# A change to a kernel

A Trainium2 kernel in raw Bass. Each change is traced through the code before it is run; then its result is given, and at the end why.

## The inputs

From the reference program:

~~~python
D_MODEL = 1024
BATCH = 1
SEQ = 256
DEPTH = 1
HEAD_DIM = 64
N_HEADS_A = 8
N_KV_A = 2
GQA_GROUP = N_HEADS_A // N_KV_A
N_HEADS_B = 8
WIDTH_A = N_HEADS_A * HEAD_DIM
WIDTH_B = N_HEADS_B * HEAD_DIM
KV_WIDTH_A = N_KV_A * HEAD_DIM
IN_WIDTH = WIDTH_A + 2 * KV_WIDTH_A + 3 * WIDTH_B
D_FF = 2816
CONV_WIDTH = 3
GRID_W = 64
ROPE_THETA = 10000.0
ROPE_AXIS_DIM = HEAD_DIM // 2
Q_BLOCK = 128
DIL_BLOCK = 64
DILATED_PATTERNS = ((128, 1), (512, 4), (2048, 16))
NORM_EPS = 1e-6
NEG_INF = -1e30
DEPTH_2 = 2
CTX_LEN = 256
ATT_HEADS = 8
ATT_HEAD_DIM = 64
ATT_QK_DIM = ATT_HEADS * 2 * ATT_HEAD_DIM
ATT_V_DIM = ATT_HEADS * 2 * ATT_HEAD_DIM
ROPE_BASE = 10000.0
ROPE_PAIRS = ATT_HEAD_DIM // 4
SSD_D_INNER = 2 * D_MODEL
SSD_HEAD_DIM = 64
SSD_HEADS = SSD_D_INNER // SSD_HEAD_DIM
SSD_GROUPS = 8
SSD_STATE = 128
SSD_CONV = 5
SSD_CHUNK = 128
SSD_CONV_DIM = SSD_D_INNER + 2 * SSD_GROUPS * SSD_STATE
D_FF_2 = 4 * D_MODEL
N_BRANCH = 2
N_MOD = 6
_drawn_inputs = setup_inputs
def setup_inputs(seed=0):
    out = dict(first_inputs(seed))
    for name, value in second_inputs(seed + 1).items():
        if name != "x":
            out[name + "_2"] = value
    return out
def setup_inputs(seed=0):
    import zlib
    import numpy as np
    out = dict(_drawn_inputs(seed))
    spreads = {}
    factors = {'conv_b': 4.52,
     'norm_mix_g_2': 4.553,
     'conv_b_2': 8.0,
     'ssd_d_2': 8.0,
     'ssd_norm_g_2': 7.683,
     'lambda_q1_2': 4.79,
     'lambda_k1_2': 8.0,
     'lambda_q2_2': 8.0,
     'lambda_k2_2': 8.0,
     'attn_subln_g_2': 8.0}
    for name, (base, spread) in spreads.items():
        noise = np.random.default_rng([zlib.crc32(name.encode()), seed]).standard_normal(out[name].shape)
        drawn = base * np.exp(spread * noise) if base else spread * noise
        out[name] = __import__('jax').numpy.asarray(drawn.astype(out[name].dtype))
    for name, factor in factors.items():
        out[name] = (out[name] * factor).astype(out[name].dtype)
    return out
~~~

## The kernel

This version passes the check below. Parts that the changes do not touch are left out, as marked.

~~~python
from contextlib import ExitStack, contextmanager
import numpy as np
import concourse.bass as bass
from concourse import mybir
F32 = mybir.dt.float32
F32R = mybir.dt.float32r
ALU = mybir.AluOpType
ACT = mybir.ActivationFunctionType
AX = mybir.AxisListType
P = 128
SEQ = 256
T = 2 * SEQ
D = 1024
KT = D // P
LT = SEQ // P
# ... lines 16 to 24 left out
GROUPS = 8
# ... lines 26 to 30 left out
YT = SSD_IN // P
N_MOD = 48
SLOTS = 4
SLAB = 2048
C_Z, C_X, C_B, C_C, C_DT, C_GA, C_GS = 3072, 5120, 7168, 8192, 9216, 9280, 10304
def shape_constants():
# ... lines 37 to 49 left out
    col = np.tile(np.arange(64, dtype=np.float32), 4)
# ... lines 51 to 70 left out
    def skip(self, sem, k=1):
        self.n[sem.name] = self.n.get(sem.name, 0) + k
# ... lines 73 to 77 left out
    def made(self, sem, k=1):
        self.skip(sem, k)
        return sem, k
    def need(self, sem, k=1):
        self.skip(sem, k)
        return sem, self.value(sem)
# ... lines 84 to 97 left out
def two_blocks(nc, a, const, out):
    with ExitStack() as ctx:
        def sb(name, shape):
            return ctx.enter_context(nc.sbuf_tensor(name, shape, F32))
        def sem(name):
            return ctx.enter_context(nc.semaphore(name))
# ... lines 104 to 106 left out
        AT, n_work = {}, 0
        with ExitStack() as plain:
            def work(name, *shape):
# ... lines 110 to 112 left out
                return plain.enter_context(nc.sbuf_tensor(name, [P, *shape], F32))
            xT = work("xT", KT, T)
            hT = work("hT", KT, T)
            ring = work("ring", SLOTS, SLAB)
            big1 = work("big1", 8192)
            big2 = work("big2", 8192)
            mid_v = work("mid_v", 4096)
            mid_o = work("mid_o", 4096)
            mid_a = work("mid_a", 4096)
        R = ctx.enter_context(nc.sbuf_tensor("rounded", [P, n_work], F32R))
        def view(buf, at, *dims):
            n = int(np.prod(dims))
            flat = buf[:, at:at + n]
            if len(dims) == 1:
                return flat
            if len(dims) == 2:
                return flat.rearrange("p (a b) -> p a b", a=dims[0])
            return flat.rearrange("p (a b c) -> p a b c", a=dims[0], b=dims[1])
# ... lines 131 to 164 left out
        def col(name, j=0):
            return V[:, rows[name] + j:rows[name] + j + 1]
# ... lines 167 to 206 left out
        tile_ready = sem("tile_ready")
        act_freed = sem("act_freed")
        dve_freed = sem("dve_freed")
        turned = sem("turned")
        turned_freed = sem("turned_freed")
# ... lines 212 to 215 left out
        squares, mean_sq, rms_ready, scaled = map(sem, ("squares", "mean_sq", "rms_ready", "scaled"))
# ... lines 217 to 235 left out
        split_ready = sem("split_ready")
        round_ready = sem("round_ready")
        hi_ready = sem("hi_ready")
        lo_ready = sem("lo_ready")
# ... lines 240 to 247 left out
        slab_loaded, slab_freed, slab_used, first_slab, up_slabs = [], [], [], {}, []
# ... lines 249 to 268 left out
        raw1 = view(big1, 0, 14, SEQ)
        sq1 = view(big2, 18 * SEQ, 14, SEQ)
        v1 = view(mid_v, 0, LT, 640)
        rot1 = view(big1, 14 * SEQ, 3, 2 * SEQ)
        o1 = view(mid_o, 0, LT, D)
        mix1 = view(mid_a, 0, KT, SEQ)
        cv1 = view(big2, 0, 2, 2, SEQ)
        qT = [view(big1, 0, KT, T), view(big1, 0, KT, SEQ)]
        kT = view(big1, KT * T, KT, T)
        v2 = view(mid_v, 0, TT, D)
# ... lines 279 to 281 left out
        prob = view(big2, 0, 2, 2 * T)
        amat = view(big2, 4 * T, 2, T)
        amatT = view(big2, 6 * T, 2, T)
        atmp = view(big2, 8 * T, 2, T)
        yg = [view(big2, 0, YT, T), view(big2, 0, YT, SEQ)]
        merged = [view(mid_a, 0, KT, T), view(mid_a, 0, KT, SEQ)]
        gs = xT
        x_back = [view(big2, KT * T, KT, T), view(big2, KT * T, KT, SEQ)]
        y_diag = view(K, 9 * P, TT, P)
        def slabs_at(*names):
            return [AT[name] + n * SLAB for name in names for n in range(2)]
        mix_at = [slabs_at("big2"), [AT["mid_a"] + SLAB, AT["big1"] + SLAB] + slabs_at("big2")]
        first_q = [slabs_at("mid_v"), [AT["mid_a"] + SLAB, AT["mid_a"]]]
        gate_at = [slabs_at("big2"), [AT["big1"] + 2 * SLAB, AT["mid_v"]] + slabs_at("big2")]
# ... lines 296 to 301 stand in the diff
        att_hi, att_lo = by_layer("big1", KT), by_layer("big1", KT, KT * T)
        EARLY_Y = [5, 8]
        def places(*spans):
            return [AT[name] + at for name, first, end, step in spans for at in range(first, end, step)]
        y_hi_at = [places(("big1", 1536, 2560, T), ("big1", 6656, 8192, T), ("big1", 0, 1536, T), ("big1", 2560, 6656, T)),
                   places(("big1", 1536, 2560, SEQ), ("big1", 6656, 7680, SEQ), ("big1", 0, 1536, SEQ), ("big1", 2560, 3072, SEQ))]
        y_lo_at = [places(("mid_a", 0, 2048, T), ("mid_v", 3072, 3584, T), ("mid_a", 2048, 4096, T), ("mid_v", 0, 3072, T),
                          ("mid_v", 3584, 4096, T)),
                   places(("mid_a", 2048, 4096, SEQ), ("mid_a", 0, 2048, SEQ))]
        def y_hi(l, f):
            return view(R, y_hi_at[l][f], T if l == 0 else SEQ)
        def y_lo(l, f):
            return view(R, y_lo_at[l][f], T if l == 0 else SEQ)
        hs_hi, hs_lo = view(R, AT["mid_o"], KT, T), view(R, AT["hT"], KT, T)
        def half_hi(s):
            return AT["ring"] + s * SLAB + SLAB // 2
        def group_hi(s, q):
            return half_hi(s) if q < 2 else AT["xT"] + (q - 2) * SLAB
        back = [view(mid_o, 0, KT, T), view(mid_o, 0, KT, SEQ)]
        merged_hi, merged_lo = by_layer("hT", KT), by_layer("mid_o", KT)
        hm_hi = [view(R, AT["mid_v"], KT, T), view(R, AT["mid_v"], KT, SEQ)]
        hm_lo = view(R, AT["hT"], KT, T)
        ffn_hi, ffn_lo = view(R, AT["big1"], FFT, SEQ), view(R, AT["big2"] + 8 * SEQ, FFT, SEQ)
        up_at = slabs_at("mid_o") + [AT["mid_a"]]
        up_rest_at = [AT["mid_a"] + SLAB, AT["mid_v"] + SLAB, AT["big1"] + 3 * SLAB]
        down_at = [AT["mid_o"] + SLAB, AT["mid_a"], AT["mid_a"] + SLAB, AT["mid_o"]]
        last_gate = nc.dram_tensor("last_gate", (KT, P), F32, kind="Internal").ap()
        last_x, res = view(mid_v, SLAB, LT, D), view(mid_v, 0, LT, D)
# ... lines 330 to 374 left out
        def _(sp):
            c = Counts(sp)
            done = slab_freed
            loaded = [0] * SLOTS
            total = [0]
            def booked(freed_at, n=1, used_at=None):
                s = len(done) % SLOTS
                loaded[s] += 16 * n
                slab_loaded.append((slot_loaded[s], loaded[s]))
                done.append(freed_at)
                slab_used.append(used_at or freed_at)
# ... lines 386 to 389 left out
            def freed(slab):
                if slab >= SLOTS:
                    sp.wait_ge(*done[slab - SLOTS])
# ... lines 393 to 408 left out
            def slabs(n, kt, width, src, tiles_done, body=SLOTS, parts=None):
                parts = parts or (lambda s, j: [(slot(s, kt, width), src(j))])
# ... lines 411 to 414 left out
                if turns >= 3:
                    slope = tiles_done(2 * body) - tiles_done(body)
                    s0 = len(done) - body
                    with sp.Fori(1, turns) as i:
                        for q in range(body):
                            s = (s0 + q) % SLOTS
                            sp.wait_ge(tile_ready, i * slope + (total[0] + tiles_done(body + q - SLOTS + 1) - slope))
                            for dst, part in parts(s, i * body + q):
                                sp.dma_start(dst, part).then_inc(slot_loaded[s], 16)
                    for j in range(body, body * turns):
                        booked((tile_ready, total[0] + tiles_done(j + 1)), len(parts(0, 0)))
                    for j in range(body * turns, n):
                        load(lambda s: parts(s, j), tiles_done(j + 1))
                total[0] += tiles_done(n)
# ... lines 429 to 436 left out
                    sp.dma_start(vstage[r % P:r % P + 1, r // P, e * HD:(e + 1) * HD],
                                 a[name].rearrange("(a b) -> a b", a=1)).then_inc(vec_loaded, 16)
            sp.dma_start(xin[:, LT:TT, :], a["ctx_2"][0].rearrange("(t p) d -> p t d", p=P)).then_inc(ctx_loaded, 16)
            slabs(1, KT, 256, None, lambda j: 2 * j, parts=lambda s, j: [
                (slot(s, KT, 256)[:, :, n * HD:(n + 1) * HD], w_in[:, :, 512 + HD * (n // 2):576 + HD * (n // 2)])
# ... lines 442 to 449 stand in the diff
                s = len(done) % SLOTS
                freed(len(done))
                for e in range(2):
                    c0 = j * P + e * D_FF
                    sp.dma_start(slot(s, KT, 256)[:, :, e * P:(e + 1) * P], w_up[:, :, c0:c0 + P]).then_inc(slot_loaded[s], 16)
                booked((split_ready, j + 1), 2, (tile_ready, total[0] + 2 * (j + 1)))
            total[0] += 2 * FFT
            halves = FFT // 2
            first_slab["down"] = len(done)
            for n in range(KT):
                slabs(2, halves, P, lambda j: w_down[:, halves * j:halves * (j + 1), n * P:(n + 1) * P],
                      lambda j: (j + 1) // 2)
            for l in range(LAYERS):
                wi = of_layer("w_in_2", l)
                first_slab["q", l] = len(done)
# ... lines 465 to 470 left out
                first_slab["attn_o", l] = len(done)
# ... lines 472 to 474 left out
                after = [1, 2, 4, per_group]
# ... lines 476 to 484 left out
                s0 = len(done)
# ... lines 486 to 488 left out
                with sp.Fori(1, GROUPS) as g:
                    for q in range(4):
                        s = (s0 + q) % SLOTS
                        sp.wait_ge(tile_ready, g * per_group + (total[0] + after[q] - per_group))
# ... lines 493 to 538 left out
        def _(pe):
            c = Counts(pe)
            slab, tile, bank4, fences = [0], [0], [0], [0]
# ... lines 542 to 570 left out
            def mod_rows_of(n):
                w = slot(weights(), 2, D).rearrange("p k (t g q) -> p k t g q", g=4, q=32)
                done, kk = divmod(n, 4)
                if kk == 0 and done > 1:
                    pe.wait_ge(mod_copied, done - 1)
# ... lines 576 to 581 left out
            splits = [0]
            def split_weights(hi_at, lo_at, kt, width, k, place=None):
                s, n = slab[0] % SLOTS, splits[0]
                hi_at = hi_at if place is None else [place]
# ... lines 586 to 588 left out
                pe.wait_ge(*c.need(split_ready))
                return part_of_slab(hi_at, n, kt, width), part_of_slab(lo_at, n, kt, width) if lo_at else lo_slab(s, kt, width)
            def to_features(n, rhs, cols, freed, kt=KT, width=256, halves=1, loads=1, body=None,
                            rest=None, hi_at=None, lo_at=None, after=None, row_ready=None, first_at=(None, None), aside=4, first_rows=None,
                            begin=True, end=True, held=None, last_rows=None):
# ... lines 594 to 596 left out
                body = body or SLOTS * halves
                def work(j, i):
# ... lines 599 to 604 left out
                    for m in range(per_slab):
# ... lines 606 to 620 left out
                        if half == halves - 1:
                            mm.then_inc(*c.made(tile_ready))
# ... lines 623 to 625 left out
                def side_by_side():
# ... lines 627 to 630 left out
                    parts = []
                    for k in range(kt):
                        row_ready()
                        for m, b in enumerate(banks):
# ... lines 635 to 640 left out
                            if k == kt - 1:
                                mm.then_inc(*c.made(tile_ready))
# ... lines 643 to 657 left out
            def to_tokens(n, width, n_tok, freed, parts=None, hi_at=None, after=None):
                def work(j, i):
                    if parts:
                        w_hi, w_lo = split_weights(hi_at, None, KT, width, 16)
                        passes = [(parts[0], w_hi), (parts[0], w_lo), (parts[1], w_hi)]
                    else:
                        passes = [(hT, slot(weights(), KT, width))]
                    for t in range(n_tok):
                        b = tile[0] % 4
                        ring_wait(freed)
                        for k in range(KT):
                            for n_pass, (x, w) in enumerate(passes):
                                mm = pe.matmul(PS[:, b, 0:width], x[:, k, t * P:(t + 1) * P], w[:, k, :],
                                               start=(k == 0 and n_pass == 0),
                                               stop=(k == KT - 1 and n_pass == len(passes) - 1))
                        mm.then_inc(*c.made(tile_ready))
                        tile[0] += 1
                        if after:
                            after(j * n_tok + t)
                bodies(n, SLOTS, work, [(tile_ready, SLOTS * n_tok), (freed, SLOTS * n_tok)]
                       + [(q, 16) for q in slot_loaded] + [(split_ready, SLOTS)] * (parts is not None))
# ... lines 679 to 713 left out
            def one_behind(sq, cols, halves=1, first=1):
                def after(n):
                    k, half = divmod(n, halves)
                    if k >= first and half == halves - 1:
                        for done in range(0 if k == first else k - 1, k):
                            mean_square(done, sq, cols)
                return after
            def rows(n=1):
                return lambda: pe.wait_ge(*c.need(lo_ready, n))
            def turn_begin():
                c.skip(turned_freed, -4)
            def turn_end():
                pe.wait_ge(*c.need(turned_freed, 4))
            def turn(parts):
                b = 4 + bank4[0] % 4
                bank4[0] += 1
                ring_wait(turned_freed)
# ... lines 731 to 749 left out
            lat = lambda k: hT[:, k, 0:SEQ]
# ... lines 751 to 756 left out
            to_features(2, lat, SEQ, act_freed, first_rows=lambda: pe.wait_ge(*c.need(scaled)), end=False)
# ... lines 758 to 762 left out
            n_left = [min(P, n_rows - n * P) for n in range(n_stage)]
            for b in range(V_TURNS):
                turn([vstage[0:n_left[n], n, :] for n in range(4 * b, min(4 * b + 4, n_stage))])
            to_features(1, lat, SEQ, act_freed, loads=4, begin=False, end=False)
            to_tokens(1, 128, LT, act_freed)
            turn_end()
# ... lines 769 to 785 stand in the diff
                kind, hp, q = UNITS1[u]
                if u == UNITS1.index(("B", 0, 0)):
                    pe.wait_ge(*c.need(head_normed, 8))
                if u >= 2:
                    pe.wait_ge(*c.need(p_ready))
                for e in range(2):
# ... lines 792 to 837 left out
            bank4[0] = 0
            turn_begin()
            for f in range(KT):
                if f == 3:
                    pe.wait_ge(*c.need(o_done))
                if f == KT // 2:
# ... lines 844 to 852 stand in the diff
                        rest=lambda k: hm_lo[:, k, 0:SEQ], hi_at=up_at, lo_at=up_rest_at, end=False)
            splits[0] = 0
            def last_chunks(k):
                if k >= FFT - 2:
                    sem, freed_first = c.sofar(dve_freed)
                    pe.wait_ge(sem, freed_first + 1 + 2 * (k - (FFT - 2)))
            to_features(2 * KT, lambda k: ffn_hi[:, k, :], SEQ, dve_freed, kt=FFT // 2, width=P, halves=2, body=2 * KT,
                        rest=lambda k: ffn_lo[:, k, :], hi_at=down_at, after=one_behind(hT, T, 2),
                        begin=False, last_rows=last_chunks)
            for l in range(LAYERS):
                if l == 0:
                    mean_square(KT - 1, hT, T, (1, 1, 7))
                else:
                    mean_of_sums(hT, (3, 1, 7))
                c.skip(scaled, 2 * KT)
                n_half = 2 if l == 0 else 1
                q_cols = n_half * SEQ
                in_parts = dict(rest=lambda k: h_lo[:, k, 0:q_cols], hi_at=mix_at[l])
                hi = lambda k: h_hi[:, k, 0:q_cols]
                to_features(4, hi, q_cols, act_freed, row_ready=rows(), first_at=first_q[l], end=False, **in_parts)
                to_features(4, lambda k: h_hi[:, k, :], T, act_freed, rest=lambda k: h_lo[:, k, :], hi_at=mix_at[l],
                            begin=False, end=False)
# ... lines 875 to 943 left out
                to_features(4, lambda k: att_hi[l][:, k, :], q_cols, dve_freed, rest=lambda k: att_lo[l][:, k, :],
                            hi_at=mix_at[l], after=decay_sums, begin=False)
# ... lines 946 to 953 left out
                def product(n, parts=range(2), begins=False):
# ... lines 955 to 957 left out
                    if parts[0] == 0:
                        if n not in (3, 5):
                            c.skip(slot_loaded[s], 32 if q == 2 else 16)
                            pe.wait_ge(*c.need(split_ready))
# ... lines 962 to 965 left out
                        elif n in gate_before and not begins:
                            pe.wait_ge(*c.need(dve_freed))
                    width = P if q < 2 else 256
                    w_hi, w_lo = view(R, group_hi(s, q), KT, width), lo_slab(s, KT, width)
                    if n < 4:
                        m, cols = (P, q_cols) if n == 3 else (0, T)
                        for k in range(KT):
                            if begins and n == 0:
                                pe.wait_ge(*c.need(lo_ready))
# ... lines 975 to 987 left out
                    if n < 4 or parts[-1] == 1:
                        mm.then_inc(*c.made(tile_ready))
# ... lines 990 to 1068 left out
                def skip_gate(j, rows=range(KT)):
                    s, b = (s0 + j) % SLOTS, gate_bank(l, j)
                    if rows[0] == 0:
                        c.skip(slot_loaded[s], 16)
                        pe.wait_ge(*c.need(split_ready))
                        if j >= 3:
                            pe.wait_ge(*c.need(act_freed))
                        elif j == 0:
                            wait_silu(4 - l)
                        elif l == 0 or j == 2:
                            pe.wait_ge(*c.need(dve_freed))
# ... lines 1080 to 1084 left out
                    if rows[-1] == KT - 1:
                        mm.then_inc(*c.made(tile_ready))
# ... lines 1087 to 1115 left out
                pe.wait_ge(*c.need(act_freed, 3))
                to_features(KT, lambda k: y_hi(l, k), q_cols, dve_freed, kt=YT, width=P,
                            rest=lambda k: y_lo(l, k), hi_at=gate_at[l], body=KT, end=False, last_rows=lambda k: pe.wait_ge(*c.need(lo_ready)))
                c.skip(gated, KT)
                to_features(4, lambda k: merged_hi[l][:, k, :], q_cols, dve_freed, rest=lambda k: merged_lo[l][:, k, :],
                            hi_at=gate_at[l], row_ready=rows(), aside=2, begin=False, after=one_behind(out_sq[l], q_cols, first=2) if l else None)
# ... lines 1122 to 1130 left out
                def last_hidden(n):
                    def wait(k):
                        if k == 0 or k >= n - 3:
                            pe.wait_ge(*c.need(lo_ready))
                    return wait
                if l == 0:
                    for half in range(2):
                        begun = first_row if half == 0 else dict(held=dve_freed, body=HIDT // 4)
                        to_features(HIDT // 4, h_of, T, lo_ready, end=False, **h_parts, **begun)
                        to_features(KT, hid_of, T, dve_freed, kt=YT, width=P, body=KT, end=half == 1,
                                    last_rows=last_hidden(YT), **hid_parts)
                else:
# ... lines 1143 to 1148 left out
                    for n in range(2):
                        for kk in range(OUT_SLABS):
                            w_hi, w_lo = split_weights(mlp_at[l], None, OUT_KT, 512, 16)
                            for t in range(LT):
                                if n == 0 and kk == 0:
                                    pe.wait_ge(*c.need(lo_ready))
                                elif n == 0 and kk == OUT_SLABS - 1 and t == 0:
                                    pe.wait_ge(*c.need(lo_ready, 2))
# ... lines 1157 to 1163 left out
                                if kk == OUT_SLABS - 1:
                                    mm.then_inc(*c.made(tile_ready))
# ... lines 1166 to 1169 left out
        def _(act):
            c = Counts(act)
            tile, bank4, fences = [0], [2], [0]
# ... lines 1173 to 1181 left out
            def square_of_tile(k, sq, cols):
                act.wait_ge(*c.need(dve_freed))
# ... lines 1184 to 1186 left out
            def round_first(slabs, n, at):
                act.wait_ge(*slab_loaded[slabs[n]])
                act.activation(view(R, at[n], SLAB), ring[:, slabs[n] % SLOTS, :], ACT.Copy).then_inc(*c.made(round_ready))
            def unload(dst, cols, func=ACT.Copy, scale=1.0):
                b = tile[0] % 4
                tile[0] += 1
                act.wait_ge(*c.need(tile_ready))
                act.activation(dst, PS[:, b:b + 1, 0:cols], func, scale=scale).then_inc(*c.made(act_freed))
# ... lines 1195 to 1198 left out
            def round_part(n, at, slab, size=SLAB):
                act.activation(view(R, at[n % len(at)], size), ring[:, slab % SLOTS, 0:size], ACT.Copy)\
                    .then_inc(*c.made(round_ready))
            def round_slab(slabs, n, at, size=SLAB):
                if n >= len(slabs):
                    return
                act.wait_ge(*slab_loaded[slabs[n]])
                if n >= len(at):
                    act.wait_ge(*slab_used[slabs[n - len(at)]])
                round_part(n, at, slabs[n], size)
            def passed(n):
                c.skip(tile_ready, n)
                tile[0] += n
            def turned_to(dst, n, gain=None, freed=turned_freed):
                b = 4 + bank4[0] % 4
                bank4[0] += 1
                act.wait_ge(*c.need(turned))
                if gain is None:
                    act.activation(dst, PS[:, b, 0:n], ACT.Copy).then_inc(*c.made(freed))
                else:
                    act.activation(dst, PS[:, b, 0:n], ACT.Copy, scale=gain).then_inc(*c.made(freed))
            act.wait_ge(*c.need(vec_ready))
            act.activation(spare[:, 0:1], eps[:, 0:1], ACT.Sqrt)
            for t in range(LT):
                act.wait_ge(x_loaded[t], 16)
                act.activation(x_squares[:, t, :], xin[:, t, :], ACT.Square, accum_out=x_sums[:, t:t + 1])\
                    .then_inc(*c.made(act_step))
            act.wait_ge(*c.sofar(act_step))
# ... lines 1227 to 1233 stand in the diff
                act.wait_ge(small_loaded, 16 * 9 * LAYERS)
                act.activation(neg_a[:, :, :], head_in[:, :, 64:128], ACT.Exp).then_inc(*c.made(lam_exp))
                act.wait_ge(turned_freed, SETUP_TURNS)
                for e, name in enumerate(("c_2", "c_ctx_2")):
                    act.activation(craw[:, :, e], V[:, rows[name]:rows[name] + KT], ACT.Copy).then_inc(*c.made(act_step))
                act.wait_ge(*c.sofar(act_step))
                act.activation(ctan[:, :, :], craw[:, :, :], ACT.Tanh, scale=0.5).then_inc(*c.made(cond_tanh))
            def unload_head(j):
                b = tile[0] % 4
                tile[0] += 1
                act.wait_ge(*c.need(tile_ready))
                act.activation(sq1[:, j, :], PS[:, b, 0:SEQ], ACT.Square).then_inc(*c.made(head_sq))
                act.activation(raw1[:, j, :], PS[:, b, 0:SEQ], ACT.Copy).then_inc(*c.made(act_freed))
            def head_roots(n):
# ... lines 1248 to 1253 stand in the diff
            for j in range(4, 6):
# ... lines 1255 to 1264 stand in the diff
            for n in range(4, 7):
                head_roots(n)
            for t in range(LT):
                unload(v1[:, t:t + 1, P + 256:P + 512], 256)
            def exp1(u):
# ... lines 1270 to 1278 left out
            def weightsT(u, n):
# ... lines 1280 to 1282 left out
                act.activation(amatT[:, u % 2, 0:n], PS[:, 6, 0:n], ACT.Copy).then_inc(*c.made(at_ready))
            def squares_of_half(t, e):
                act.activation(view(big1, 5120, 512), o1[:, t, e * 512:(e + 1) * 512], ACT.Square,
# ... lines 1286 to 1302 left out
            c.skip(a_ready, 2)
            c.skip(o_ready, 2)
            for t in range(LT):
                act.wait_ge(o_done, n_u - LT + 1 + t)
                squares_of_half(t, 1)
            c.skip(o_done, n_u)
# ... lines 1309 to 1330 stand in the diff
                    b = (tile0 + 2 * j + e) % 4
                    act.wait_ge(*c.need(tile_ready))
                    act.activation(cv1[:, j % 2, e, :], PS[:, b, 0:SEQ], ACT.Identity, scale=col("conv_w", 44 + 22 * e + j),
                                   bias=col("conv_b", 22 * e + j)).then_inc(*c.made(conv_mid))
                round_slab(ups, 3 + j, up_at)
                if j >= FFT - 2:
                    round_slab(downs, j - (FFT - 2), down_at, down_words)
# ... lines 1338 to 1344 left out
            c.skip(dve_freed, 2 * FFT)
            for n in range(2, len(downs)):
                round_slab(downs, n, down_at, down_words)
                if n >= 5 and n % 2:
                    square_of_tile((n - 5) // 2, hT, T)
            passed(KT)
            for l in range(LAYERS):
# ... lines 1352 to 1354 left out
                s0 = first_slab["q", l]
                a0 = first_slab["attn_o", l]
# ... lines 1357 to 1371 left out
                for k in range(KT):
                    halves_of = [slice(e * SEQ, (e + 1) * SEQ) for e in range(2)]
                    act.wait_ge(*c.need(scaled, 2))
# ... lines 1375 to 1378 left out
                    ins.then_inc(*c.made(hi_ready))
# ... lines 1380 to 1445 left out
                def round_of_group(g, q):
# ... lines 1447 to 1449 left out
                    act.activation(view(R, group_hi(s, q), words), ring[:, s, 0:words], ACT.Copy).then_inc(*c.made(round_ready))
# ... lines 1451 to 1454 left out
                for k in range(KT // 2):
                    act.activation(hs_hi[:, k, :], hT[:, k, :], ACT.Copy).then_inc(*c.made(hi_ready))
                act.wait_ge(*c.need(dt_one))
                act.activation(dtx[4][:, :, :], dtx[3][:, :, :], ACT.Ln).then_inc(*c.made(dt_ln))
                for k in range(KT // 2, KT):
                    act.activation(hs_hi[:, k, :], hT[:, k, :], ACT.Copy).then_inc(*c.made(hi_ready))
# ... lines 1461 to 1465 left out
                for t in range(TT):
# ... lines 1467 to 1473 left out
                    if t == 0:
                        act.wait_ge(*c.need(dve_freed, KT // 2))
# ... lines 1476 to 1480 left out
                act.wait_ge(*c.need(dve_freed, KT // 2))
# ... lines 1482 to 1490 left out
                def middle(g, p, j):
                    act.wait_ge(*c.need(tile_ready))
# ... lines 1493 to 1500 left out
                def gate_of_z(p, b):
                    act.wait_ge(*c.need(tile_ready))
# ... lines 1503 to 1545 left out
                def round_of_gate(j):
                    s = (g0 + j) % SLOTS
                    act.wait_ge(*slab_loaded[g0 + j])
                    act.activation(view(R, half_hi(s), SLAB // 2), ring[:, s, 0:SLAB // 2], ACT.Copy).then_inc(*c.made(round_ready))
                def skip_gate(j):
                    act.wait_ge(*c.need(tile_ready))
                    act.activation(gs[:, j, 0:q_cols], PS[:, gate_bank(l, j), 0:q_cols], ACT.Tanh, scale=0.5).then_inc(*c.made(act_freed))
                def turn_of(g, p, last=None, first=False):
                    after = g + 1 < GROUPS
# ... lines 1555 to 1601 left out
                def gained(tiles):
                    for f in tiles:
                        act.activation(y_hi(l, f), yg[l][:, f, :], ACT.Copy, scale=col("ssd_norm_g_2", l * YT + f))\
                            .then_inc(*c.made(hi_ready))
# ... lines 1606 to 1658 left out
                def rests_done(n):
                    act.wait_ge(lo_ready, rests_before + n)
# ... lines 1661 to 1696 left out
                for k in range(KT):
                    act.wait_ge(*c.need(gated))
                    act.activation(merged_hi[l][:, k, :], back[l][:, k, :], ACT.Copy).then_inc(*c.made(hi_ready))
# ... lines 1700 to 1712 left out
                for k in range(KT):
                    act.wait_ge(*c.need(scaled, halves))
                    for e in range(halves):
                        r = slice(e * SEQ, (e + 1) * SEQ)
                        act.activation(hm_hi[l][:, k, r], PS[:, 5 + k % 3, r], ACT.Identity, bias=mod[:, 24 + k, e:e + 1])\
                            .then_inc(*c.made(hi_ready))
# ... lines 1719 to 1721 left out
                def square(n):
# ... lines 1723 to 1727 left out
                    act.activation(hid_hi[l][:, n:n + 1, :], PS[:, b:b + 1, 0:q_cols], ACT.Copy).then_inc(*c.made(hi_ready))
# ... lines 1729 to 1757 left out
            for t in range(LT):
# ... lines 1759 to 1767 left out
                act.activation(res[:, t, 0:512], res[:, t, 0:512], ACT.Copy, scale=s_inv[:, t:t + 1]).then_inc(*c.made(out_ready))
# ... lines 1769 to 1771 left out
        def _(dve):
# ... lines 1773 to 1778 left out
            def settle(sem=None):
                dve.wait_ge(*c.sofar(sem or dve_step))
# ... lines 1781 to 1786 left out
            def norm(gain, cols, rest=None):
# ... lines 1788 to 1797 left out
                for k in range(KT):
                    if rest and k >= 3:
                        dve.wait_ge(*taken[k - 3])
                    for e in range(-(-cols // SEQ)):
                        r = slice(e * SEQ, (e + 1) * SEQ)
                        dst = PS[:, 5 + k % 3, r] if rest else hT[:, k, r]
                        dve.scalar_tensor_tensor(out=dst, in0=xT[:, k, r], scalar=gain(k, e), in1=rstd[:, r],
                                                 op0=ALU.mult, op1=ALU.mult).then_inc(*c.made(scaled))
# ... lines 1806 to 1813 left out
            def next_tile():
                b = tile[0] % 4
                tile[0] += 1
                dve.wait_ge(*c.need(tile_ready))
# ... lines 1818 to 1830 left out
            bank4 = [2 + KT]
            def rest_of_turned(lo, hi, gain, n):
                b = 4 + bank4[0] % 4
                bank4[0] += 1
                dve.wait_ge(*c.need(hi_ready))
                dve.scalar_tensor_tensor(out=lo, in0=PS[:, b, 0:n], scalar=gain, in1=hi, op0=ALU.mult, op1=ALU.subtract)\
                    .then_inc(*c.made(turned_freed))
            def rest_of(lo, x, hi):
                dve.wait_ge(*c.need(hi_ready))
                dve.tensor_tensor(lo, x, hi, ALU.subtract).then_inc(*c.made(lo_ready))
            def copy_mods(n):
                done, kk = divmod(n, 4)
                dve.wait_ge(*c.need(mod_ready))
                if kk == 3:
                    m0 = 8 * (done % (N_MOD // 8))
                    turned_rows = mod_rows[:, done % 2, :]
                    dve.transpose(turned_rows, PS[:, 4 + done % 2, 0:256]).then_inc(*c.made(mod_copied))
# ... lines 1848 to 1861 left out
            def from_turn(dst, n, parts=1):
# ... lines 1863 to 1866 left out
                dve.tensor_copy(dst, src.rearrange("p (a b) -> p a b", a=parts) if parts > 1 else src)\
                    .then_inc(*c.made(turned_freed))
# ... lines 1869 to 1871 left out
            settle(turned_freed)
            dve.wait_ge(const_loaded, 16)
            dve.wait_ge(*c.need(rms_ready))
            step(dve.reciprocal(x_rstd, x_rms))
            settle()
            for t in range(LT):
                dve.tensor_scalar(x_diag[:, t, :], ident, x_rstd[:, t:t + 1], None, ALU.mult).then_inc(*c.made(rms_diag))
            dve.wait_ge(*c.need(rms_spread))
# ... lines 1880 to 1885 stand in the diff
                    pr = view(big1, 14 * SEQ + (2 * l + n) * HD, HD)
                    step(dve.tensor_tensor(pr, lam_in[:, l, 2 * n, :], lam_in[:, l, 2 * n + 1, :], ALU.mult))
                    settle()
                    ins = dve.reduce_sum(lam_s[:, 2 * l + n:2 * l + n + 1], pr, AX.X)
                    if l == LAYERS - 1 and n == 1:
# ... lines 1891 to 2009 left out
                    settle(a_ready)
                if u in (3, 5):
                    norm_head(12 + (u - 3) // 2)
                if u - 2 in mods_of[0]:
                    copy_mods(mods_of[0][u - 2])
# ... lines 2015 to 2020 stand in the diff
            norm(lambda k, e: col("norm2_g", k), SEQ,
                 lambda k: rest_of(hm_lo[:, k, 0:SEQ], PS[:, 5 + k % 3, 0:SEQ], hm_hi[1][:, k, :]))
            tile0 = tile[0]
            for j in range(FFT):
                for e in range(2):
                    b = (tile0 + 2 * j + e) % 4
                    dve.wait_ge(*c.need(conv_mid))
                    c.skip(tile_ready)
                    cv = cv1[:, j % 2, e, :]
                    step(dve.scalar_tensor_tensor(out=cv[:, 1:SEQ], in0=PS[:, b, 0:SEQ - 1], scalar=col("conv_w", 22 * e + j),
                                                  in1=cv[:, 1:SEQ], op0=ALU.mult, op1=ALU.add))
                    settle()
                    dve.scalar_tensor_tensor(out=cv[:, 0:SEQ - 1], in0=PS[:, b, 1:SEQ], scalar=col("conv_w", 88 + 22 * e + j),
# ... lines 2034 to 2039 left out
                dve.tensor_tensor(PS[:, bv, 0:SEQ], PS[:, bg, 0:SEQ], cv1[:, j % 2, 1, :], ALU.mult).then_inc(*c.made(dve_freed))
                settle()
                settle(dve_freed)
                dve.tensor_tensor(ffn_lo[:, n, :], PS[:, bv:bv + 1, 0:SEQ], ffn_hi[:, n, :], ALU.subtract)\
                    .then_inc(*c.made(dve_freed))
# ... lines 2045 to 2051 left out
            for k in range(KT):
                b = next_tile()
                dve.tensor_tensor(xT[:, k, 0:SEQ], xT[:, k, 0:SEQ], PS[:, b, 0:SEQ], ALU.add).then_inc(*c.made(dve_freed))
            for l in range(LAYERS):
# ... lines 2056 to 2058 left out
                def rest_of_mix(k):
                    dve.wait_ge(*c.need(hi_ready))
# ... lines 2061 to 2064 left out
                    ins.then_inc(*c.made(lo_ready))
# ... lines 2066 to 2127 left out
                for t in range(TT):
                    b = next_tile()
                    dve.tensor_tensor(dtx[0][:, t, :], PS[:, b, 0:64], head_in[:, l, 0:64], ALU.add).then_inc(*c.made(dve_freed))
# ... lines 2131 to 2153 left out
                dve.wait_ge(act_freed, act_total(l, 1))
                def merge(n):
                    b = next_tile()
                    h = merged[l][:, n:n + 1, :]
                    dve.scalar_tensor_tensor(out=h, in0=h, scalar=1.0, in1=PS[:, b:b + 1, 0:q_cols], op0=ALU.add,
                                             op1=ALU.mult).then_inc(*c.made(dve_freed))
# ... lines 2160 to 2202 left out
                def gate_of_z(p, b):
# ... lines 2204 to 2206 left out
                    dve.scalar_tensor_tensor(out=h, in0=h, scalar=1.0, in1=PS[:, (4 + b) % 3, :], op0=ALU.add, op1=ALU.mult)\
                        .then_inc(*c.made(dve_freed))
# ... lines 2209 to 2248 left out
                def rest_of_y(tiles):
                    for f in tiles:
                        if f == YT - 2:
                            dve.wait_ge(*c.need(sq_added, 2 * GROUPS - 1))
                        dve.wait_ge(*c.need(hi_ready))
                        dve.scalar_tensor_tensor(out=y_lo(l, f), in0=yg[l][:, f, :], scalar=col("ssd_norm_g_2", l * YT + f),
                                                 in1=y_hi(l, f), op0=ALU.mult, op1=ALU.subtract).then_inc(*c.made(lo_ready))
# ... lines 2256 to 2297 left out
                dve.wait_ge(act_freed, act_total(l, 2))
# ... lines 2299 to 2305 left out
                for k in range(KT):
# ... lines 2307 to 2309 left out
                    dve.tensor_tensor(g, g, PS[:, b, 0:q_cols], ALU.mult).then_inc(*c.made(dve_freed))
# ... lines 2311 to 2315 left out
                def add_gated(gate_of, src=xT, sq=None):
                    for k in range(KT):
                        b = next_tile()
                        for e in range(halves):
# ... lines 2320 to 2322 left out
                            if e == halves - 1:
                                ins.then_inc(*c.made(dve_freed))
# ... lines 2325 to 2327 left out
                def rest_of_mlp(k):
                    dve.wait_ge(*c.need(hi_ready, halves))
                    for e in range(halves):
                        r = slice(e * SEQ, (e + 1) * SEQ)
                        dve.scalar_tensor_tensor(out=hm_lo[:, k, r], in0=PS[:, 5 + k % 3, r], scalar=mod[:, 24 + k, e:e + 1],
                                                 in1=hm_hi[l][:, k, r], op0=ALU.add, op1=ALU.subtract)\
                            .then_inc(*c.made(lo_ready))
# ... lines 2335 to 2340 left out
                def rest_of_hidden(n, b):
                    dve.wait_ge(*c.need(hi_ready))
                    dve.tensor_tensor(hid_lo[l][:, n, :], PS[:, b, 0:q_cols], hid_hi[l][:, n, :], ALU.subtract)\
                        .then_inc(*c.made(lo_ready))
# ... lines 2345 to 2386 left out
        def _(pool):
# ... lines 2388 to 2406 left out
            def rest_in_place(s, hi_at, lo_at, size):
# ... lines 2408 to 2410 left out
                ins.then_inc(*c.made(split_ready))
            def rests(slabs, at, body=SLOTS, size=SLAB, lo_at=None):
                with c.loop(len(slabs) // body, [(round_ready, body), (split_ready, body)]):
                    for q in range(body):
                        s = slabs[q] % SLOTS
                        pool.wait_ge(*c.need(round_ready))
                        lo = lo_at[q] if lo_at else AT["ring"] + s * SLAB
                        rest_in_place(s, at[q % len(at)], lo, size)
            def split(slabs, hi_at):
                def one(q, i, slope, free_slope):
# ... lines 2421 to 2426 left out
                    raw, hi = ring[:, s, :], view(R, hi_at[n % 2], SLAB)
                    for r in in_pieces(SLAB):
# ... lines 2429 to 2431 left out
                    rest_in_place(s, hi_at[n % 2], AT["ring"] + s * SLAB, SLAB)
                    split_slabs.append(slabs[q])
                body, turns = min(4, len(slabs)), len(slabs) // 4
                for q in range(body):
                    one(q, 0, 0, 0)
                if turns >= 2:
                    moved = [(slab_loaded[slabs[q + body]][1] - slab_loaded[slabs[q]][1],
                              slab_used[slabs[q + body]][1] - slab_used[slabs[q]][1]) for q in range(body)]
                    with c.loop(turns - 1, [(pool_step, body), (split_ready, body)]) as i:
                        for q in range(body):
                            one(body + q, i, *moved[q])
                    split_slabs.extend(slabs[2 * body:])
            def first_rests(slabs, at):
# ... lines 2445 to 2450 stand in the diff
            for l in range(LAYERS):
                ny = len(y_chunks(l))
                q_cols = ny * P
                if l == 0:
                    s0 = first_slab["q", l]
# ... lines 2456 to 2461 left out
                    a0 = first_slab["attn_o", l]
                    split(range(a0, a0 + 4), mix_at[l])
                else:
                    s0 = first_slab["q", l]
                    first_rests(range(s0, s0 + 4), first_q[l] + mix_at[l][2:4])
                    rests(range(s0 + 4, s0 + 16), mix_at[l])
                    a0 = first_slab["attn_o", l]
                    rests(range(a0, a0 + 4), mix_at[l])
                s0 = first_slab["ssd", l]
                def rest_of_group(q):
                    s, words = (s0 + q) % SLOTS, SLAB // 2 if q < 2 else SLAB
                    pool.wait_ge(*c.need(round_ready))
                    rest_in_place(s, group_hi(s, q), AT["ring"] + s * SLAB, words)
# ... lines 2475 to 2494 left out
                def group(g, p):
                    nxt, after = g + 1 < GROUPS, g + 2 < GROUPS
# ... lines 2497 to 2606 left out
~~~

## The check

Each version is built for the chip and then run in the instruction-level simulator with its race detector on. The run must end, and the outputs must be finite and agree with the reference within bounds. A version can fail by a data race, a semaphore race, a deadlock, NaN or inf, wrong values, a read of memory that it has not written, or a refusal by the build. The simulator fills memory that was never written with NaN and refuses most reads of bytes that still belong to an earlier tile.

## Change 1, to the kernel above

~~~diff
--- before.py
+++ after.py
@@ -296,6 +296,9 @@
         mlp_at = [slabs_at("mid_o"), slabs_at("mid_a") + [AT["mid_o"] + SLAB, AT["mid_o"]]]
         first_mlp = [[AT["big1"] + 2 * SLAB, AT["big1"] + 3 * SLAB], mlp_at[1][0:2]]
         out_sq = [view(big1, 0, KT, T), view(mid_v, SLAB, KT, SEQ)]
+        lat_hi, lat_lo = view(R, AT["big2"], KT, SEQ), view(R, AT["big2"] + SLAB, KT, SEQ)
+        mix_hi, mix_lo = view(R, AT["mid_a"], KT, SEQ), view(R, AT["big2"], KT, SEQ)
+        in_at, out_at = slabs_at("mid_a"), [AT["mid_v"] + SLAB, AT["big1"] + 3 * SLAB]
         h_hi, h_lo = view(R, AT["mid_o"], KT, T), view(R, AT["big2"] + KT * T, KT, T)
         def by_layer(name, tiles_n, at=0):
             return [view(R, AT[name] + at, tiles_n, T), view(R, AT[name] + at, tiles_n, SEQ)]
@@ -442,8 +445,10 @@
                 for n in range(4)])
             slabs(1, KT, 128, lambda j: w_in[:, :, 640:768], lambda j: 2 * j)
             sp.dma_start(K[:, 3 * P:], const[:, 3 * P:]).then_inc(tables_loaded, 16)
+            first_slab["in"] = len(done)
             wide(w_in, 768, 6)
             load_mods(len(mods_of[0]))
+            first_slab["out"] = len(done)
             wide(w_out, 0, 4)
             for j in range(FFT):
                 up_slabs.append(len(done))
@@ -769,17 +774,20 @@
             bank4[0] = 2
             for n in range(3):
                 head_squares(n)
-            to_features(4, lat, SEQ, act_freed, begin=False, end=False)
+            in_parts = dict(rest=lambda k: lat_lo[:, k, :], hi_at=in_at)
+            pe.wait_ge(*c.need(lo_ready, KT))
+            to_features(4, lambda k: lat_hi[:, k, :], SEQ, act_freed, begin=False, end=False, **in_parts)
             head_squares(3)
             pe.wait_ge(tables_loaded, 16)
             pe.wait_ge(*c.need(head_normed, 6))
             for n in range(3):
                 pe.matmul(PS[:, 4 + n, :], turn1, raw1[:, 2 * n:2 * n + 2, :], start=True, stop=True).then_inc(*c.made(rot_ready))
-            to_tokens(1, 256, LT, act_freed)
+            to_tokens(1, 256, LT, act_freed, parts=(lat_hi, lat_lo), hi_at=in_at)
             pe.wait_ge(*c.need(rot_done, 3))
             for n in range(4, 7):
                 head_squares(n)
-            to_tokens(1, 256, LT, act_freed)
+            to_tokens(1, 256, LT, act_freed, parts=(lat_hi, lat_lo), hi_at=in_at)
+            splits[0] = 0
             ring_end(act_freed)
             c.skip(head_rms, 4)
             def scores1(u):
@@ -844,9 +852,12 @@
                     pe.wait_ge(*c.need(tok_scaled, LT))
                 turn([o1[:, t, f * P:(f + 1) * P] for t in range(LT)])
             bank4[0] = 2 + KT
-            c.skip(turned_freed, -4)
-            to_features(4, lambda k: mix1[:, k, :], SEQ, dve_freed, after=one_behind(hT, SEQ),
-                        first_rows=lambda: pe.wait_ge(*c.need(turned_freed)))
+            def later_mix(k):
+                if k >= KT - 4:
+                    pe.wait_ge(*c.need(turned_freed))
+            to_features(4, lambda k: mix_hi[:, k, :], SEQ, dve_freed, after=one_behind(hT, SEQ), rest=lambda k: mix_lo[:, k, :],
+                        hi_at=out_at, last_rows=later_mix)
+            splits[0] = 0
             mean_square(KT - 1, hT, SEQ, (1, 1, 3))
             c.skip(scaled, KT)
             to_features(FFT, lambda k: hm_hi[1][:, k, :], SEQ, dve_freed, loads=2, body=FFT, row_ready=rows(), aside=2,
@@ -1227,7 +1238,6 @@
             act.activation(x_rms, x_sums, ACT.Sqrt, scale=1.0 / D, bias=eps[:, 0:1]).then_inc(*c.made(rms_ready))
             c.skip(turned, SETUP_TURNS)
             c.skip(turned_freed, SETUP_TURNS)
-            c.skip(scaled, KT)
             def conditions():
                 act.wait_ge(*c.need(lam_sum))
                 act.activation(lam_s[:, 4:8], lam_s[:, 0:4], ACT.Exp).then_inc(*c.made(lam_exp))
@@ -1248,6 +1258,10 @@
                 act.wait_ge(*c.need(head_ms))
                 act.activation(sq1[:, 2 * n:2 * n + 2, :], PS[:, 4 + n % 4, :].rearrange("p (a b) -> p a b", a=2), ACT.Sqrt,
                                scale=1.0 / HD, bias=eps[:, 0:1]).then_inc(*c.made(head_rms))
+            ins_of = range(first_slab["in"], first_slab["in"] + 6)
+            for k in range(KT):
+                act.wait_ge(*c.need(scaled))
+                act.activation(lat_hi[:, k, :], hT[:, k, 0:SEQ], ACT.Copy).then_inc(*c.made(hi_ready))
             for j in range(4):
                 unload_head(j)
             conditions()
@@ -1255,10 +1269,14 @@
                 unload_head(j)
             for t in range(LT):
                 unload(v1[:, t:t + 1, 0:P], P)
+            for n in range(2):
+                round_slab(ins_of, n, in_at)
             for n in range(3):
                 head_roots(n)
             for j in range(6, 14):
                 unload_head(j)
+                if j in (7, 9, 11, 13):
+                    round_slab(ins_of, (j - 3) // 2, in_at)
             head_roots(3)
             for t in range(LT):
                 unload(v1[:, t:t + 1, P:P + 256], 256)
@@ -1309,22 +1327,27 @@
             roots_of_half(1)
             c.skip(tok_scaled, 2 * LT)
             bank4[0] = 0
+            outs = range(first_slab["out"], first_slab["out"] + 4)
+            for n in range(2):
+                round_slab(outs, n, out_at)
             for f in range(KT):
-                turned_to(mix1[:, f, :], SEQ, col("outa_norm_g", f) if f < 4 else col("outb_norm_g", f - 4))
+                turned_to(mix_hi[:, f, :], SEQ, col("outa_norm_g", f) if f < 4 else col("outb_norm_g", f - 4), hi_ready)
             bank4[0] = 2 + KT
             passed(KT)
             ups = up_slabs
             downs = range(first_slab["down"], first_slab["down"] + 2 * KT)
             for k in range(KT):
                 square_of_tile(k, hT, SEQ)
-                if k in (3, 5):
-                    round_slab(ups, k // 2 - 1, up_at)
+                if k in (1, 3):
+                    round_slab(outs, 2 + k // 2, out_at)
+                if k in (4, 5):
+                    round_slab(ups, k - 4, up_at)
             root(SEQ)
             for k in range(KT):
                 act.wait_ge(*c.need(scaled))
                 act.activation(hm_hi[1][:, k, :], PS[:, 5 + k % 3, 0:SEQ], ACT.Copy).then_inc(*c.made(hi_ready))
             round_slab(ups, 2, up_at)
-            c.skip(lo_ready, KT)
+            c.skip(lo_ready, 2 * KT)
             tile0 = tile[0]
             def taps(j):
                 for e in range(2):
@@ -1880,6 +1903,9 @@
             for k in range(KT):
                 dve.scalar_tensor_tensor(out=hT[:, k, 0:SEQ], in0=xT[:, k, 0:SEQ], scalar=x_gain[:, k:k + 1],
                                          in1=PS[:, 4, 0:SEQ], op0=ALU.mult, op1=ALU.mult).then_inc(*c.made(scaled))
+            settle(scaled)
+            for k in range(KT):
+                rest_of(lat_lo[:, k, :], hT[:, k, 0:SEQ], lat_hi[:, k, :])
             dve.wait_ge(small_loaded, 16 * 9 * LAYERS)
             for l in range(LAYERS):
                 for n in range(2):
@@ -2015,6 +2041,10 @@
             settle(mod_read)
             c.skip(t_ready, 2)
             scale_half(1)
+            bank4[0] = 0
+            for f in range(KT):
+                rest_of_turned(mix_lo[:, f, :], mix_hi[:, f, :], col("outa_norm_g", f) if f < 4 else col("outb_norm_g", f - 4), SEQ)
+            bank4[0] = 2 + KT
             for k in range(KT):
                 b = next_tile()
                 dve.tensor_tensor(xT[:, k, 0:SEQ], xT[:, k, 0:SEQ], PS[:, b, 0:SEQ], ALU.add).then_inc(*c.made(dve_freed))
@@ -2445,6 +2475,8 @@
                 for n, hi_at in enumerate(at):
                     pool.wait_ge(*c.need(round_ready))
                     rest_in_place(slabs[n] % SLOTS, hi_at, AT["ring"] + slabs[n] % SLOTS * SLAB, SLAB)
+            rests(range(first_slab["in"], first_slab["in"] + 6), in_at, body=6)
+            rests(range(first_slab["out"], first_slab["out"] + 4), out_at)
             rests(up_slabs, up_at, body=FFT, lo_at=(FFT // 2) * up_rest_at)
             rests(range(first_slab["down"], first_slab["down"] + 2 * KT), down_at, size=FFT // 2 * P)
             c.skip(o_done, len(UNITS1))
~~~

### Trace

1. Inventory of the hunks.
- Views: `lat_hi`/`lat_lo` at big2 0..2048 and 2048..4096; `mix_hi` at mid_a 0..2048; `mix_lo` at big2 0..2048; `in_at` is both halves of mid_a; `out_at` is mid_v 2048..4096 and big1 6144..8192.
- sp: `first_slab["in"]` and `first_slab["out"]` are recorded.
- pe, input: a wait of `lo_ready` by 8, then four feature slabs and two token slabs with split operands.
- pe, output: `later_mix` through `last_rows` replaces `first_rows`, and the `c.skip(turned_freed, -4)` before it goes.
- act: `c.skip(scaled, KT)` goes; 8 copies to `lat_hi`; rounds of 6 input slabs, 4 output slabs and the moved first up slabs; the turned copies go to `mix_hi` and raise `hi_ready`; `c.skip(lo_ready, 2 * KT)`.
- dve: 8 `rest_of` into `lat_lo`, 8 `rest_of_turned` into `mix_lo`.
- pool: two `rests` calls (6 slabs and 4 slabs) ahead of the up slabs.

2. Overlap of the new views. `lat_hi`/`lat_lo` end at word 4096 of big2 and `sq1` starts at 18*256 = 4608, so they are disjoint. `prob` takes big2 0..2048, but ACT starts the units after `unload(v1[:, t:t + 1, P + 256:P + 512], 256)`, which waits for the last `to_tokens` tile. That orders an ACT write there after the PE reads. The bodies of the rotation and of `exp1` are left out, and so is the place of `xin`.

3. Do the lat handshakes close? DVE raises `scaled` 8 times; ACT needs 1..8 and raises `hi_ready` 1..8. DVE has `settle(scaled)`, then `rest_of` needs `hi_ready` 1..8 and raises `lo_ready` to 8. PE waits for 8. ACT performs the copies before `conditions()`, which needs DVE's later `lam_sum`, so there is no cycle. The later up rows raise `lo_ready` to 16, which agrees with ACT's `2 * KT`.

4. Input slabs. ACT rounds slabs 0 and 1 to mid_a 0 and 2048. After j = 7 it rounds slab (7-3)//2 = 2, whose `slab_used` entry is slab 0's tiles, heads 6 and 7, already unloaded. After j = 9, 11 and 13 come slabs 3, 4 and 5 in the same way. PE's `splits` runs 0..5, four in features and two in tokens, alternating the two places as `at[n % len(at)]` does. Pool's `rests(..., body=6)` is one turn and raises `split_ready` six times. Counts agree, and `splits[0] = 0` restarts the next group.

5. Output rows. With `turned_freed` at base b, `turn_begin` sets PE's count to b-4 and eight turns bring it to b+4, so the turn of f = 7 has already waited for features 0..3. `later_mix` then waits b+5..b+8 for k = 4..7, total b+8. DVE raises `turned_freed` only after reading `mix_hi` and writing `mix_lo`, so the wait covers both. One question stays: the printed `last_rows` calls use `width=P`, one tile per slab, and this one has two tiles. A repeat at the second tile would ask for b+9. The deciding lines are left out, so nothing is claimed.

6. Output slabs and the buffers after them. Slabs 2 and 3 are rounded at k = 1 and 3, after tiles 1 and 3 are freed, so slabs 0 and 1 have been consumed. Up 1 is rounded at k = 5, after tile 5, when slab 2 at mid_v+2048 has been read; Pool's low part of up 1 goes there next. Up 2's low part at big1+6144 follows the rounds of `hm_hi`, after all 8 tiles. Those reuses are ordered.

7. Who else counts `split_ready`? Pool now raises it 6 + 4 = 10 times before the first up slab. PE uses `c.need(split_ready)`, relative to its own count, so PE passes 6, 10 and then 11 for up 0. On SP the line is absolute and stands as unchanged context: `booked((split_ready, j + 1), 2, (tile_ready, total[0] + 2 * (j + 1)))`. In the kernel before the change Pool's first `rests` was the up slabs, so up j's release was indeed value j+1. Now up j's release is value 11+j.

8. Follow SP. `freed(len(done))` waits `done[slab - SLOTS]`. For up 0..3 that is output slabs 0..3 by `tile_ready`, still right. For up 4 the entry is up 0's `(split_ready, 1)`. Up 3's wait already implied all 8 output tiles, and PE's split waits imply `split_ready` at least 10. So up 4's wait passes at once, with no tie to Pool's rest of up 0. Up 5 waits for 2, up 6 for 3, and so on to up 13, which waits for up 9's 10; all pass immediately. Up 14 waits for 11, which is only up 0's release.

9. Is there another order that protects the slot? Up 6 reuses up 2's slot. ACT reads up 2 in `round_slab(ups, 2, up_at)`, after `root(SEQ)` and the eight `hm_hi` copies, long after the eighth output tile that let SP proceed. Pool's `rest_in_place` of up 2 comes later still. Neither is waited for by SP. Even the DMA of up 2 need not have completed when up 6 is issued into the same bytes, and up 10 follows too. The Trainium skill's DMA page says two DMAs through one engine or queue are not ordered in their writes, and only the completion semaphore is an order. So a write against a write and a write against ACT's and Pool's reads are unordered on every schedule.

10. Secondary effect. `slot_loaded[s]` now receives increments from several loads in flight, so ACT's `slab_loaded` wait for up 2 can be met by parts of up 6. That is a semaphore race from the same cause. The bytes are also wrong: up 2's slot may hold up 6 or up 10.

11. Weighing. The new input and output paths count correctly where printed; the `last_rows` doubt cannot be settled. The stale absolute threshold in the up loads is certain: ten earlier increments of `split_ready` release ring slots before they have been read. The first thing expected is a data race on a ring slot, between an up-slab DMA and the earlier load or its readers; the semaphore race on `slot_loaded` is the nearest alternative.

Verdict before the run: it fails with a data race (chance of passing: 4 in 100).

### Result

The version failed with a data race.

~~~text
RaceCondition: Single-core race (core 0)
WRITE(ring) without proper synchronization with prior op READ(ring) which is Pool instruction #64, but this WRITE is only synchronized with Pool instructions through #63. The current op is SDMA packets on HWDGE queue of SP (qSPDynamicHW) engines 0,1,2,3,4,5,6,7,8,9,10,11,12,13,14,15 (#70 on engine 0).
Prior Instruction I-21884 :  PL TensorTensor wait:S[round_ready]>=11 out=[dt.float32r@rounded_set+43008:[[45056, 128], [1, 512]]] in=[dt.float32@ring_set+4096:[[8192, 128], [1, 512]], dt.float32r@rounded_set+36864:[[45056, 128], [1, 512]]] op=AluOpType.subtract 
Current Instruction I-149 :  SP DMACopy wait:S[split_ready]>=1 out=[dt.float32@ring_set+4096:[[8192, 128], [256, 8], [1, 128]]] in=[dt.float32@in_w_up_dram_set+512:[[5632, 128], [720896, 8], [1, 128]]] queue=qSPDynamicHW mode=Copy oob_is_err=True cce_op=AluOpType.bypass single_packet=False ant_dge_precooked=True  update:S[slot_loaded2]+=16
~~~

## Trying a fix

Steps 7 and 8 found it. I-149 writes up 4 into slot 2 (`slot_loaded2`) after `split_ready` >= 1, while I-21884, Pool #64, waiting for `round_ready` >= 11, still reads up 0 there. The threshold needs the ten earlier rests; no other printed absolute count needs it.

~~~diff
--- before.py
+++ after.py
@@ -458,5 +458,5 @@
                     c0 = j * P + e * D_FF
                     sp.dma_start(slot(s, KT, 256)[:, :, e * P:(e + 1) * P], w_up[:, :, c0:c0 + P]).then_inc(slot_loaded[s], 16)
-                booked((split_ready, j + 1), 2, (tile_ready, total[0] + 2 * (j + 1)))
+                booked((split_ready, 6 + 4 + j + 1), 2, (tile_ready, total[0] + 2 * (j + 1)))
             total[0] += 2 * FFT
             halves = FFT // 2
~~~

Up 4 now waits for value 11, raised with Pool's rest of up 0, and each later up load waits for the rest of the slab four before it. The first down loads inherit the same correct releases. The wait order is that of the version before the change, so no new cycle is expected. What remains is what the race may have hidden: a repeated call of `later_mix` at a second tile, or a reuse of big1 or big2 in left-out lines. Chance of passing: 77 in 100.

The patched version passed the check.

The pass confirms that the ten added increments explain the race and that no second fault stops this check, so the doubts about `later_mix` and left-out buffer reuses did not come true there; the patched version was not run on a chip. The patch cures the fault: each up load from up 4 on again waits for the rest of the slab four before it. It gives up no part of the change, and no printed line shows another place to mend.

## Why change 1 failed

The rule comes from the code: `split_ready` is one running count, so where SP books a ring slot's release on it as an absolute count, that count must be no lower than the one at which Pool has finished that slab. Before the change, Pool's first rests were those of the up slabs, so `j + 1` was that count. On a chip, only a semaphore holds the DMA behind Pool's read, the Trainium skill saying that engines synchronise only through semaphores; up 0's words could be overwritten first. No run printed here shows wrong values.

The trace in hindsight. Step 7 decided it, by setting Pool's ten extra increments against the absolute `j + 1`. Step 8 named the reported load. Step 9 then worked through up 6 and up 2, while the message stopped on an earlier pair with the same cause.

Step 5 leans on left-out lines for how `last_rows` behaves with two tiles, and step 8 on the body of `wide`. The patched version keeps `later_mix` and passed, which settles step 5's doubt for the check. Step 10's mixed loads on `slot_loaded` are not in the message, which reports the data race alone; the corrected threshold removes their cause.

To carry over. When a change adds increments of a shared semaphore ahead of existing ones, recompute every wait written as an absolute count on that semaphore that is meant to reach one of the increments behind the new ones, including a release booked on another engine in a line the diff leaves alone.
